# A change to a kernel

A Trainium2 kernel in Tile. Each change is traced through the code before it is run; then its result is given, and at the end why.

## The inputs

From the reference program:

~~~python
D_MODEL = 1024
BATCH = 1
SEQ = 1024
DEPTH = 1
DEC_BATCH = 1
DEC_SEQ = 1024
PAST_LEN = 128
HEAD_DIM = 64
N_HEADS_A = D_MODEL // (2 * HEAD_DIM)
N_HEADS_B = D_MODEL // (2 * HEAD_DIM)
N_KV_B = N_HEADS_B // 4
WIDTH_A = N_HEADS_A * HEAD_DIM
WIDTH_B = N_HEADS_B * HEAD_DIM
MIX_WIDTH = WIDTH_A + WIDTH_B
KV_WIDTH_B = N_KV_B * HEAD_DIM
IN_COLS = 3 * WIDTH_A + WIDTH_B + 2 * KV_WIDTH_B
IN_SPLITS = (WIDTH_A, 2 * WIDTH_A, 3 * WIDTH_A, 3 * WIDTH_A + WIDTH_B, 3 * WIDTH_A + WIDTH_B + KV_WIDTH_B)
DILATED_PATTERNS = ((128, 1), (512, 4), (2048, 16))
N_MEM = 256
N_HEADS_MEM = 4
HEAD_DIM_MEM = D_MODEL // N_HEADS_MEM
D_FF = 2816
CONV_W = 3
GRID_W = 64
ROPE_THETA = 10000.0
Q_BLOCK = 128
LN_EPS = 1e-5
RMS_EPS = 1e-6
kernel_name = 'hybrid_dilated_axial_gqa_encoder'
_first_inputs = setup_inputs
_narrow_inputs = setup_inputs
~~~

The reference program's inputs, by name, type and shape:

~~~text
x_prompt: float32 [1, 1024, 1024]
x_sample: float32 [1, 1024, 1024]
mem_prompt: float32 [1, 256, 1024]
mem_sample: float32 [1, 256, 1024]
w_in: float32 [1, 1024, 2304]
q_norm_g: float32 [1, 64]
k_norm_g: float32 [1, 64]
out_norm_a: float32 [1, 512]
out_norm_b: float32 [1, 512]
w_o: float32 [1, 1024, 1024]
ln1_g: float32 [1, 1024]
ln1_b: float32 [1, 1024]
wc_q: float32 [1, 1024, 1024]
wc_k: float32 [1, 1024, 1024]
wc_v: float32 [1, 1024, 1024]
wc_o: float32 [1, 1024, 1024]
ln2_g: float32 [1, 1024]
ln2_b: float32 [1, 1024]
w_up: float32 [1, 1024, 5632]
conv_w: float32 [1, 3, 2816]
conv_b: float32 [1, 2816]
w_down: float32 [1, 2816, 1024]
ln3_g: float32 [1, 1024]
ln3_b: float32 [1, 1024]
~~~

## The kernel

This version passes the check below. Parts that the changes do not touch are left out, as marked.

~~~python
import itertools
import math
from contextlib import ExitStack
import numpy as np
import concourse.bass as bass
import concourse.tile as tile
from concourse import mybir
F32 = mybir.dt.float32
F32R = mybir.dt.float32r
AF = mybir.ActivationFunctionType
ALU = mybir.AluOpType
X = mybir.AxisListType.X
D = 1024
T = 1024
NT = 8
NMEM = 256
DFF = 2816
NFF = DFF // 128
ALPHA = 2.0 ** 0.25
# ... lines 20 to 26 left out
def shape_constants():
    f = np.float32
    pos = np.arange(T)
# ... lines 30 to 38 left out
    ident = np.eye(128, dtype=f)
# ... lines 40 to 42 left out
    phase = np.where(cnt == 0, f(BIG), np.where(cnt == 1, f(0), -ln2)).astype(f)
    phase = phase.reshape(2, 128, 256).transpose(1, 0, 2)
    band = np.zeros((128, 3, 256), f)
    for j, (i, t0) in enumerate(((0, 0), (1, 64), (7, 768))):
        tq = 128 * i + np.arange(128)[:, None]
        m, rl = np.divmod(np.arange(256)[None, :], 64)
        r, l = np.divmod(rl, 16)
        tk = t0 + 64 * m + 4 * l + r
        band[:, j] = np.where(np.abs(tq - tk) <= 64, f(0), f(BIG))
    return {
        "tabs": np.ascontiguousarray(tabs.reshape(NT, 128, 8, 64).transpose(1, 0, 2, 3)),
        "ident": ident,
        "phase": np.ascontiguousarray(phase),
        "band": np.ascontiguousarray(band),
    }
def bcast_rows(ap, n):
    return bass.AP(tensor=ap.tensor, offset=ap.offset, ap=[[0, 128], [1, n]])
class Trunk:
    def __init__(self, ctx, tc, a, taps=None):
        self.ctx, self.tc, self.nc, self.a = ctx, tc, tc.nc, a
        self.taps = taps or {}
        nc = self.nc
        P = lambda name, bufs=1, **k: ctx.enter_context(tc.tile_pool(name=name, bufs=bufs, **k))
        self.dram = P("dram", 1, space=bass.MemoryType.DRAM)
        self.const = P("const")
        self.resid = P("resid", 2, side="right")
        self.raw = P("raw", 3, side="right")
        self.small = P("small", 4, side="right")
        self.psum = P("psum", 2, space=bass.MemoryType.PSUM)
# ... lines 72 to 77 stand in the diff
        return self.psum.tile([128, 512], F32, name="pO")
    def pB(self):
        self.flip ^= 1
        return self.pT() if self.flip else self.pO()
    def copy(self, out, in_, scale=None):
        if scale is None:
            self.nc.scalar.activation(out, in_, AF.Copy)
        else:
            self.nc.scalar.activation(out, in_, AF.Copy, scale=scale)
    def split(self, hi, lo, src):
        self.copy(hi, src)
        self.dve_mark = self.nc.vector.tensor_sub(lo, src, hi.bitcast(F32))
    def wsplit(self, hi, lo, raw, act=False, dve=False):
        nc = self.nc
        if act:
            self.copy(hi, raw)
        else:
            nc.gpsimd.tensor_scalar(hi, raw, 1.0, 0.0, op0=ALU.mult, op1=ALU.add)
        return (nc.vector if dve else nc.gpsimd).tensor_sub(lo, raw, hi.bitcast(F32))
    def mm3(self, out, sh, sl, mh, ml, start, stop):
        mm = self.nc.tensor.matmul
        mm(out, sh, mh, start=start, stop=False)
        mm(out, sh, ml, start=False, stop=False)
        mm(out, sl, mh, start=False, stop=stop)
    def dma(self, out, in_, more=False):
        with ExitStack() as es:
            for i in ([self.sp_last] if self.sp_last else []) + ([self.hold.pop(0)] if self.hold and not more else []):
                es.enter_context(self.tc.issue_after(i.ins))
            self.sp_last = self.nc.sync.dma_start(out, in_)
    def rpow(self, out, ms, _=None):
        self.nc.gpsimd.tensor_tensor(out, ms, self.neghalf[:, :1].to_broadcast(list(ms.shape)), op=ALU.pow)
    def constants(self):
        nc, a, const = self.nc, self.a, self.const
        self.ident = const.tile([128, 128], F32, name="ident")
        nc.scalar.dma_start(self.ident, a["ident"])
        self.neghalf = const.tile([128, 1], F32, name="neghalf")
        nc.vector.memset(self.neghalf, -0.5)
    def conv_constants(self):
        nc, a, const = self.nc, self.a, self.const
        cw = const.tile([128, 128], F32, name="cw")
        nc.vector.memset(cw, 0.0)
        for j in range(3):
            nc.sync.dma_start(cw[j * NFF:(j + 1) * NFF], a["conv_w"][0, j].rearrange("(f c) -> f c", c=128))
        nc.sync.dma_start(cw[3 * NFF:4 * NFF], a["conv_b"][0].rearrange("(f c) -> f c", c=128))
        p = self.pB()
        nc.tensor.transpose(p[:, :128], cw, self.ident)
        self.cwt = const.tile([128, 4, NFF], F32, name="cwt")
        nc.vector.tensor_copy(self.cwt.rearrange("p j f -> p (j f)"), p[:, :4 * NFF])
    def mem_in(self, xl):
        nc, a = self.nc, self.a
        mm = [self.resid.tile([128, 2, 2, 2, 512], F32R, name="mT", tag="res") for _ in range(2)]
        self.mT = mT = [mm[i // 2][:, i % 2] for i in range(4)]
        for i in range(4):
            m = xl.tile([128, 2, 512], F32, name="xt")
            nc.sync.dma_start(m, a["memT"][:, 2 * i:2 * i + 2])
            self.split(mT[i][:, :, 0], mT[i][:, :, 1], m)
    def cross_prep(self, G, U):
        nc, a, tc = self.nc, self.a, self.tc
        with ExitStack() as es:
            P = lambda name, bufs, side="left": es.enter_context(
                tc.tile_pool(name=name, bufs=bufs, side=side, reuse_waits="tile"))
            ev = P("cev", 8)
            wp = [P(f"cwp{i}", 1) for i in range(4)]
            kp = P("ckt", 6)
# ... lines 142 to 144 left out
            def colblock(w, dt):
                r = self.raw.tile([128, 8, 128], F32, name="raw")
                nc.sync.dma_start(r, a[w][0].rearrange("(k p) c -> p k c", p=128)[:, :, dt * 128:(dt + 1) * 128])
                return r
            def proj(w, dt, scale):
                r = colblock(w, dt)
                t = next(wp).tile([128, 2, 8, 128], F32R, name="wcs")
                self.wsplit(t[:, 0], t[:, 1], r)
                p = self.pB()
                for k in range(8):
                    mk = mT[k // 2]
                    self.mm3(p, t[:, 0, k], t[:, 1, k], mk[:, k % 2, 0], mk[:, k % 2, 1], k == 0, k == 7)
                o = kp.tile([128, 2, 512], F32R, name="kvT")
                self.copy(o[:, 0], p, scale)
                nc.vector.scalar_tensor_tensor(o[:, 1], p, scale, o[:, 0].bitcast(F32),
                                               op0=ALU.mult, op1=ALU.subtract)
                return o
            for h in range(4):
                kt, wq = [], []
                for d in range(2):
                    dt = 2 * h + d
                    kt.append(proj("wc_k", dt, -0.0625))
                    r = self.raw.tile([128, D], F32, name="raw")
                    self.marks.append(nc.sync.dma_start(r, a["wc_qT"][dt * 128:(dt + 1) * 128]))
                    t = next(wp).tile([128, 2, 1024], F32R, name="wcs")
                    self.split(t[:, 0], t[:, 1], r)
                    wq.append(t)
                for k in range(8):
                    p = self.pB()
                    c = slice(k * 128, k * 128 + 128)
                    for d in range(2):
                        self.mm3(p, wq[d][:, 0, c], wq[d][:, 1, c], kt[d][:, 0], kt[d][:, 1], d == 0, d == 1)
                    o = ev.tile([128, 512], F32, name="gev", tag="cev")
                    if k % 2:
                        self.copy(o, p)
                    else:
                        nc.vector.tensor_copy(o, p)
                    cs = slice((h % 2) * 256, (h % 2) * 256 + 256)
                    for g in range(2):
                        nc.sync.dma_start(G[g][h // 2, k, :, cs], o[:, g * 256:(g + 1) * 256])
            for h in range(4):
                vt, wo = [], []
                for d in range(2):
                    dt = 2 * h + d
                    vt.append(proj("wc_v", dt, 1.0))
                    r = self.raw.tile([128, D], F32, name="raw")
                    self.marks.append(nc.sync.dma_start(r, a["wc_o"][0, dt * 128:(dt + 1) * 128]))
                    t = next(wp).tile([128, 2, 1024], F32R, name="wcs")
                    self.wsplit(t[:, 0], t[:, 1], r)
                    wo.append(t)
                for g in range(2):
                    for mt in range(2):
                        c = slice(g * 256 + mt * 128, g * 256 + mt * 128 + 128)
                        for n in range(2):
                            ns = slice(n * 512, n * 512 + 512)
                            p = self.pB()
                            for d in range(2):
                                self.mm3(p, vt[d][:, 0, c], vt[d][:, 1, c],
                                         wo[d][:, 0, ns], wo[d][:, 1, ns], d == 0, d == 1)
                            o = ev.tile([128, 512], F32, name="uev", tag="cev")
                            if n:
                                self.copy(o, p)
                            else:
                                nc.vector.tensor_copy(o, p)
                            self.last_out = nc.sync.dma_start(U[g][n, h * 2 + mt], o)
    def transpose_to(self, t8, k0, src, n):
        nc = self.nc
        p = self.pA()
        for k in range(n):
            nc.tensor.transpose(p[:, k * 128:(k + 1) * 128], src[:, k * 128:(k + 1) * 128], self.ident)
        v = p[:, :n * 128].rearrange("p (k c) -> p k c", k=n)
        self.split(t8[:, 0, k0:k0 + n], t8[:, 1, k0:k0 + n], v)
    def wload(self, src, n=512, fast=0, kps=range(4), after=None, tiles=None):
        out = []
        for kp in kps:
            r = self.raw.tile([128, 2, n], F32, name="raw")
            with self.tc.issue_after(after.ins) if after else ExitStack():
                self.w_dma = self.nc.sync.dma_start(r, src(kp))
            t = tiles[kp] if tiles else self.wts.tile([128, 2, 2, n], F32R, name="wts")
            self.wsplit(t[:, :, 0], t[:, :, 1], r, fast > 0, fast > 1 or (fast == 1 and kp % 2 == 0))
            out.append(t)
        return out
    def gemm(self, out, t8, w, ks=range(8)):
        for k in ks:
            wk = w[k // 2]
            self.mm3(out, t8[:, 0, k], t8[:, 1, k], wk[:, k % 2, 0], wk[:, k % 2, 1], k == 0, k == 7)
    def phase_in(self, g, S, tabd):
# ... lines 232 to 234 left out
        es = ExitStack()
        P = lambda name, bufs=1, side="right": es.enter_context(
            self.tc.tile_pool(name=name, bufs=bufs, side=side, reuse_waits="tile"))
        xl, tabp, wk, vs, t1p = P("xl", 2, "left"), P("tabs"), P("rope", 2), P("vs", 3), P("t1p", 4)
        xT = []
        def x_in(ct):
            xt = xl.tile([128, 8, 128], F32, name="xt")
            t8 = self.t8.tile([128, 2, 8, 128], F32R, name="t8")
            n = 2 if g == 0 and ct == 0 else 1
            for j in range(n):
                k = slice(j * 8 // n, (j + 1) * 8 // n)
                nc.sync.dma_start(xt[:, k], xd[ct, :, k])
                if g == 0 and ct in (1, 3):
                    self.wsplit(t8[:, 0, k], t8[:, 1, k], xt[:, k])
                else:
                    self.split(t8[:, 0, k], t8[:, 1, k], xt[:, k])
            xT.append(t8)
        tabs = tabp.tile([128, NT, 8, 64], F32, name="tabs")
        def load_tabs():
# ... lines 254 to 256 left out
            with self.tc.issue_after(self.w_dma.ins):
                for j in range(0, NT, 2):
                    nc.sync.dma_start(tabs[:, j:j + 2], a["tabs"][:, j:j + 2])
            for q, gn in ((0, "q_norm_g"), (1, "k_norm_g")):
# ... lines 261 to 263 left out
                nc.gpsimd.tensor_mul(c, c, gt[:, None, :].to_broadcast([128, NT, 64]))
# ... lines 265 to 271 left out
        def rope(p, nh, ct, tab, half):
            nb = 64 // (2 * half)
            pv = p.rearrange("p (h b s e) -> p h b s e", h=nh, b=nb, s=2)
            t1 = t1p.tile([128, 512], F32, name="t1")[:, :nh * 64]
            t2 = wk.tile([128, 512], F32, name="t2")[:, :nh * 64]
# ... lines 277 to 279 left out
            tv = t2.rearrange("p (h b s e) -> p h b s e", h=nh, b=nb, s=2)
# ... lines 281 to 287 left out
        def headnorm(p, t1, nh):
            sq = wk.tile([128, 512], F32, name="t2")[:, :nh * 64]
# ... lines 290 to 294 left out
            tv = t1.rearrange("p (h e) -> p h e", h=nh)
            nc.gpsimd.tensor_mul(tv, tv, ss[:, :, None].to_broadcast([128, nh, 64]))
        def va_out(p, ct):
            v = t1p.tile([128, 512], F32, name="t1")
# ... lines 299 to 306 left out
        def qk_out(t1, n, dst, ct, perm):
# ... lines 308 to 312 left out
            if perm:
                p = p.rearrange("p (k l r) -> p k l r", l=16, r=4)
                hi, lo = [v[:, l].rearrange("p k (m r l) -> p (k m) l r", m=2, r=4) for l in range(2)]
            else:
                p = p.rearrange("p (k c) -> p k c", k=n)
                hi, lo = v[:, 0], v[:, 1]
# ... lines 319 to 321 left out
        todo = []
        for ch in range(5):
# ... lines 324 to 329 left out
            first = []
            if ch == 0:
# ... lines 332 to 339 left out
                if g == 0:
                    first = [self.pB() for _ in range(4)]
# ... lines 342 to 345 left out
                w4 = self.resid.tile([128, 4, 2, 2, 256], F32R, name="res")
# ... lines 347 to 349 left out
            for ct in range(NT):
# ... lines 351 to 361 left out
                elif ch == 3:
                    t1 = rope(p, 8, ct, 4, 16)
                    headnorm(p, t1, 8)
                    todo.append((t1, 4, S["qb"], ct, False))
                else:
                    t1 = rope(p[:, :128], 2, ct, 6, 16)
# ... lines 368 to 380 left out
    def attention(self, g, S):
        nc, a = self.nc, self.a
        es = ExitStack()
        P = lambda name, bufs=1: es.enter_context(
            self.tc.tile_pool(name=name, bufs=bufs, reuse_waits="tile"))
# ... lines 386 to 406 left out
        gain = {}
        def gain_loads():
            for nme in ("out_norm_a", "out_norm_b"):
                gain[nme] = gn.tile([128, 512], F32, name=nme)
                self.dma(gain[nme], bcast_rows(a[nme], 512))
        o1s = self.resid.tile([128, 8, 512], F32, name="res")
        o2s = self.resid.tile([128, 8, 512], F32, name="res")
# ... lines 414 to 434 left out
        def a_loads(h):
# ... lines 436 to 444 left out
            hs = slice(h * 64, h * 64 + 128)
# ... lines 446 to 452 left out
        def a_unit(h, kind, u):
            e = {}
            def qk():
# ... lines 456 to 472 left out
                for n in range(4):
                    i = 4 * u + n
                    m = phase[:, i % 2] if kind == 0 else band[:, 0 if i == 0 else (2 if i == 7 else 1)]
                    nc.vector.tensor_tensor_reduce(out=s[:, n], in0=p[:, n * 256:(n + 1) * 256], in1=m,
                                                   scale=1.0, scalar=3.0e38, op0=ALU.add, op1=ALU.min,
# ... lines 478 to 482 left out
            def tp():
                s = e["s"]
                pt = e["pt"] = ptp.tile([128, 4, 2, 128], F32, name="pta", tag="pt")
                for half in range(2):
# ... lines 487 to 490 left out
                    o = pt[:, 2 * half:2 * half + 2].rearrange("p a b c -> p (a b c)")
                    if half:
                        nc.vector.tensor_copy(o, p)
                    else:
                        self.copy(o, p)
            def pv1():
                pt = e["pt"]
                po = self.pO()
                hs = slice((h % 2) * 64, (h % 2) * 64 + 64)
                for n in range(4):
                    i = 4 * u + n
                    for j in range(2):
                        if kind == 0:
                            v = hd[h]["v1"][:, 2 * (i // 2) + j, hs]
                        else:
                            v = hd[h]["v2"][:, 7 + j if i == 0 else (9 + j if i == 7 else i - 1 + j), hs]
                        nc.tensor.matmul(po[:, n * 64:(n + 1) * 64], pt[:, n, j], v, start=j == 0, stop=j == 1)
                dst = o1s if kind == 0 else o2s
                nc.vector.tensor_copy(dst[:, 4 * u:4 * u + 4, h * 64:(h + 1) * 64],
                                      po[:, :256].rearrange("p (t e) -> p t e", t=4))
            def pv2():
                pass
            return qk, tp, pv1, pv2
        cmb = {}
        def combine_head():
            o1v = S["o1"].rearrange("(l r) c -> l r c", r=4)
            s1v = S["s1"].rearrange("(l r) c -> l r c", r=4)
# ... lines 518 to 521 left out
            nc.sync.dma_start(st1n.rearrange("p t s h -> p t (s h)"), S["s1"].rearrange("(t p) c -> p t c", p=128))
# ... lines 523 to 534 left out
        def rmsnorm(o, gn):
            self.rmsnorm(o, gn, nm.tile([128, 512], F32, name="rsq"), sm.tile([128, 1], F32, name="rss"))
        def combine(ct):
            o1 = nm.tile([128, 512], F32, name="o1n")
            nc.sync.dma_start(o1, S["o1"][ct * 128:(ct + 1) * 128])
            v1_ = o1.rearrange("p (h e) -> p h e", h=8)
            v2_ = o2s[:, ct].rearrange("p (h e) -> p h e", h=8)
            with self.tc.issue_after(self.pool_mark.ins), self.tc.issue_after(self.dve_mark.ins):
                combine_rows(ct, o1, v1_, v2_)
        def combine_rows(ct, o1, v1_, v2_):
            nc.gpsimd.tensor_mul(v1_, v1_, cmb["w1"][:, ct, :, None].to_broadcast([128, 8, 64]))
            nc.vector.tensor_mul(v2_, v2_, cmb["w2"][:, ct, :, None].to_broadcast([128, 8, 64]))
            nc.gpsimd.tensor_add(o2s[:, ct], o2s[:, ct], o1)
            rmsnorm(o2s[:, ct], gain["out_norm_a"])
        bd = {}
        def b_loads(kv):
            if kv == 0:
                bd["v"] = slot(v2p).tile([128, 8, 2, 128], F32R, name="v2")
                self.dma(bd["v"].bitcast(F32), S["vb"].rearrange("(t p) h u e -> p t h (u e)", p=128))
                bd["ob"] = self.resid.tile([128, 8, 512], F32, name="res")
            bd["ks", kv] = k_load(S["kb"], kv)
        def b_q(h):
            bd["qs", h] = q_load(S["qb"], h)
        def b_unit(cp, h, cc):
            ct = 2 * cp + cc
            key = (cp, h)
            def qk():
# ... lines 562 to 564 left out
                p = self.pA()
                for n in range(2):
                    ns = slice(n * 512, n * 512 + 512)
                    for hl in range(2):
                        nc.tensor.matmul(p[:, ns], q[:, ct * 128:(ct + 1) * 128], ks[:, hl, ns],
# ... lines 570 to 573 left out
                nc.scalar.activation(s, p, AF.Exp, bias=mn, scale=-1.0, accum_out=bd["den", key][:, cc:cc + 1])
            def tp():
                s = bd.pop(("s", ct, h))
                if cc == 0:
                    bd["pt", key] = [ptp.tile([128, 8, 2, 128], F32R, name="ptb", tag="pt") for _ in range(2)]
                hi, lo = bd["pt", key]
                for half in range(2):
                    p = self.pT()
                    for c in range(4):
                        k = half * 4 + c
                        nc.tensor.transpose(p[:, c * 128:(c + 1) * 128], s[:, k * 128:(k + 1) * 128], self.ident)
                    kk = slice(half * 4, half * 4 + 4)
                    psplit(hi[:, kk, cc], lo[:, kk, cc], p, half == 1 and (cp, h) < (3, 5))
            def pv1():
                if cc == 0:
                    return
                hl = bd.pop(("pt", key))
                po = self.pO()
# ... lines 592 to 596 left out
                self.copy(ot[:64, 1], po[64:, :256])
                nc.vector.tensor_add(ot[:64, 0], po[:64, :256], ot[:64, 1])
            def pv2():
                if cc == 0:
                    return
                ot = bd.pop(("ot", key))
                rd = sm.tile([128, 2], F32, name="rd")
                nc.vector.reciprocal(rd, bd.pop(("den", key)))
                po = self.pO()
                for c in range(2):
                    nc.tensor.transpose(po[:, c * 64:(c + 1) * 64], ot[:64, 0, c * 128:(c + 1) * 128], self.ident[:64, :64])
                ob = bd["ob"]
                nc.vector.tensor_mul(ob[:, 2 * cp:2 * cp + 2, h * 64:(h + 1) * 64],
                                     po[:, :128].rearrange("p (t e) -> p t e", t=2),
                                     rd[:, :, None].to_broadcast([128, 2, 64]))
                if h == 7 and cp < 3:
                    for c in range(2):
                        rmsnorm(ob[:, 2 * cp + c], gain["out_norm_b"])
            return qk, tp, pv1, pv2
        units, hooks = [], {}
        def at(i, f, *args):
            hooks.setdefault(i, []).append((f, args))
# ... lines 619 to 628 left out
        for ct in range(NT):
# ... lines 630 to 634 left out
        for i in range(n + 4):
            for f, args in hooks.get(i, []):
                f(*args)
# ... lines 638 to 645 left out
        es.close()
        return o2s, bd["ob"]
    def rmsnorm(self, o, gn, sq, ss):
        nc = self.nc
        nc.scalar.activation(sq, o, AF.Square, accum_out=ss)
        nc.vector.tensor_scalar(ss, ss, 1.0 / 512, RMS_EPS, op0=ALU.mult, op1=ALU.add)
        self.rpow(ss, ss)
        nc.vector.scalar_tensor_tensor(o, o, ss, gn, op0=ALU.mult, op1=ALU.mult)
    def ln_load(self, i):
        nc, a = self.nc, self.a
        g = self.lnp.tile([128, D], F32, name="lng")
        b = self.lnp.tile([128, D], F32, name="lnb")
        nc.sync.dma_start(g, bcast_rows(a[f"ln{i}_g"], D))
        nc.sync.dma_start(b, bcast_rows(a[f"ln{i}_b"], D))
        return g, b
    def layernorm(self, y, gb, cut=0):
        nc = self.nc
        mv = self.small.tile([128, 2], F32, name="bmv")
        rs = self.small.tile([128, 2], F32, name="brs")
        st = self.small.tile([128, 2, 6], F32, name="bst")
        for j in range(2):
            nc.vector.bn_stats(st[:, j], y[:, j * 512:(j + 1) * 512])
        nc.vector.bn_aggr(mv, st)
        nc.vector.tensor_scalar_add(rs[:, 0:1], mv[:, 1:2], LN_EPS)
        self.rpow(rs[:, 0:1], rs[:, 0:1])
        l, r = slice(0, cut), slice(cut, D)
        if cut:
            nc.vector.scalar_tensor_tensor(y[:, l], y[:, l], mv[:, 0:1], gb[0][:, l],
                                           op0=ALU.subtract, op1=ALU.mult)
        nc.vector.tensor_scalar(rs[:, 1:2], mv[:, 0:1], rs[:, 0:1], -1.0, op0=ALU.mult, op1=ALU.mult)
        nc.scalar.activation(y[:, r], y[:, r], AF.Identity, bias=rs[:, 1:2], scale=rs[:, 0:1])
        last = nc.gpsimd.tensor_mul(y[:, r], y[:, r], gb[0][:, r])
        if cut:
            last = nc.gpsimd.tensor_add(y[:, r], y[:, r], gb[1][:, r])
            nc.vector.scalar_tensor_tensor(y[:, l], y[:, l], rs[:, 0:1], gb[1][:, l], op0=ALU.mult, op1=ALU.add)
# ... lines 681 to 692 stand in the diff
        self.dma(gain, bcast_rows(a["out_norm_b"], 512))
        gb = self.ln_load(1)
# ... lines 695 to 701 stand in the diff
            self.transpose_to(t8, 4, ob[:, ct], 4)
            mT.append(t8)
        for ct in range(2):
            m_t(ct)
# ... lines 706 to 717 stand in the diff
                p = self.pB()
                self.gemm(p, mT[ct], w)
                nc.vector.scalar_tensor_tensor(yt(ct)[:, ns], xr, ALPHA, p, op0=ALU.mult, op1=ALU.add)
# ... lines 721 to 743 stand in the diff
                f(*args)
        pT = [[], []]
        for n in range(2):
            w = self.wload(lambda kp: G[g][n, 2 * kp:2 * kp + 2].rearrange("k p c -> p k c"), fast=1)
            for ct in range(NT):
                if ct % 2 == 0:
                    pp = self.t8.tile([128, 2, 2, 4, 128], F32R, name="t8")
                    pT[n] += [pp[:, 0], pp[:, 1]]
                p = self.pB()
# ... lines 753 to 759 stand in the diff
                    nc.scalar.activation(s[:, js], p[:, js], AF.Exp, bias=mn[:, j:j + 1], scale=-1.0,
                                         accum_out=den[:, j:j + 1])
                nc.vector.reciprocal(den, den)
                sv = s.rearrange("p (h k) -> p h k", h=2)
                nc.gpsimd.tensor_mul(sv, sv, den[:, :, None].to_broadcast([128, 2, 256]))
                drain(1)
                todo.append((self.transpose_to, (pT[n][ct], 0, s, 4)))
        for n in range(2):
            ns = slice(n * 512, n * 512 + 512)
            w = self.wload(lambda kp: U[g][n, 2 * kp:2 * kp + 2].rearrange("k p c -> p k c"), fast=1)
            for ct in range(NT):
                p = self.pB()
                for k in range(8):
                    t = pT[k // 4][ct]
                    self.mm3(p, t[:, 0, k % 4], t[:, 1, k % 4], w[k // 2][:, k % 2, 0], w[k // 2][:, k % 2, 1],
                             k == 0, k == 7)
                v = yt(ct)[:, ns]
                nc.vector.scalar_tensor_tensor(v, v, ALPHA, p, op0=ALU.mult, op1=ALU.add)
# ... lines 778 to 872 stand in the diff
        self.constants()
        dt = lambda name, shape: self.dram.tile(shape, F32, name=name)
        G = [dt(f"G{g}", [2, 8, 128, 512]) for g in range(2)]
        U = [dt(f"U{g}", [2, 8, 128, 512]) for g in range(2)]
        tabd = dt("tabd", [128, NT, 8, 64])
        stages = stages or ("in", "prep", "att", "mid", "ffn")
        dumps = {"G0": G[0], "U0": U[0]}
        for g in range(2):
            S = {"qa": dt(f"qa{g}", [128, 2, 4, T]), "ka": dt(f"ka{g}", [128, 2, 4, T]),
                 "va": dt(f"va{g}", [T, 512]), "vc": dt(f"vc{g}", [T, 512]), "vb": dt(f"vb{g}", [T, 2, 2, 64]),
                 "qb": dt(f"qb{g}", [128, 2, 4, T]), "kb": dt(f"kb{g}", [128, 2, 1, T]),
                 "o1": dt(f"o1{g}", [T, 512]), "s1": dt(f"s1{g}", [T, 16])}
            dumps.update({k + str(g): v for k, v in S.items()})
            def gemm_pools(es, n8):
                P = lambda name, bufs, side="left": es.enter_context(
# ... lines 888 to 895 stand in the diff
                    self.phase_in(g, S, tabd)
            if g == 0 and "prep" in stages:
                self.cross_prep(G, U)
            if "att" in stages:
                o2s, ob = self.attention(g, S)
                if "oa" in self.taps:
# ... lines 902 to 912 stand in the diff
            if k in dumps:
                nc.sync.dma_start(v, dumps[k])
def trunk(tc, aps, taps=None, stages=None):
    with ExitStack() as ctx:
        Trunk(ctx, tc, aps, taps).run(stages)
_INS = ["x_prompt", "x_sample", "mem_prompt", "mem_sample", "w_in", "q_norm_g", "k_norm_g", "out_norm_a", "out_norm_b",
        "w_o", "ln1_g", "ln1_b", "wc_q", "wc_k", "wc_v", "wc_o", "ln2_g", "ln2_b", "w_up", "conv_w", "conv_b",
        "w_down", "ln3_g", "ln3_b"]
# ... lines 921 to 927 stand in the diff
        arrays[f"xT{g}"] = np.ascontiguousarray(arrays[n].reshape(NT, 128, 8, 128).transpose(0, 3, 2, 1))
    mem = np.concatenate([arrays["mem_prompt"][0], arrays["mem_sample"][0]], 0)
    arrays["memT"] = np.ascontiguousarray(mem.reshape(512, 8, 128).transpose(2, 1, 0))
    arrays["wc_qT"] = np.ascontiguousarray(arrays["wc_q"][0].T)
    aps = {n: nc.dram_tensor(n, v.shape, mybir.dt.from_np(v.dtype), kind="ExternalInput").ap()
           for n, v in arrays.items()}
    for i in range(2):
        aps[f"out{i}"] = nc.dram_tensor(f"out{i}", (T, D), F32, kind="ExternalOutput").ap()
    with tile.TileContext(nc, schedule_with_timeline_sim=True) as tc:
        trunk(tc, aps)
    r = _run(nc, [arrays], core_ids=[0])
    return tuple(np.asarray(r.results[0][f"out{i}"]).reshape(1, T, D) for i in range(2))
~~~

## The check

Each version is built for the chip and then run in the instruction-level simulator with its race detector on. The run must end, and the outputs must be finite and agree with the reference within bounds. A version can fail by a data race, a semaphore race, a deadlock, NaN or inf, wrong values, a read of memory that it has not written, or a refusal by the build. The simulator fills memory that was never written with NaN and refuses most reads of bytes that still belong to an earlier tile. Tile gives a tile its slot at its first write; tiles of one tag take their slots in the order in which the code first writes them, while other ready work may be reordered; a deadlock over slots is found when the kernel is built.

## Change 1, to the kernel above

~~~diff
--- before.py
+++ after.py
@@ -72,6 +72,8 @@
         self.flip = 0
     def pA(self):
         return self.psum.tile([128, 1024], F32, name="pS")
+    def wtile(self, name="cs"):
+        return self.wk.tile([128, 512], F32, name=name)
     def pT(self):
         return self.psum.tile([128, 512], F32, name="pT")
     def pO(self):
@@ -681,12 +683,13 @@
         else:
             nc.vector.tensor_add(y, y, gb[1])
         return last
-    def phase_mid(self, g, S, o2s, ob, G, U):
+    def phase_mid(self, g, S, o2s, ob, G, U, yD):
         nc, a = self.nc, self.a
         es = ExitStack()
         P = lambda name, bufs=1: es.enter_context(
             self.tc.tile_pool(name=name, bufs=bufs, side="right", reuse_waits="tile"))
-        wk = P("mid", 2)
+        self.lnp = P("lnp")
+        wtile = self.wtile
         x = a["x_prompt" if g == 0 else "x_sample"][0]
         w_o = a["w_o"][0].rearrange("(k p) c -> p k c", p=128)
         gain = self.raw.tile([128, 512], F32, name="raw")
@@ -695,7 +698,7 @@
         mT = []
         def m_t(ct):
             if ct >= NT - 2:
-                self.rmsnorm(ob[:, ct], gain, wk.tile([128, 512], F32, name="cs"),
+                self.rmsnorm(ob[:, ct], gain, wtile(),
                              self.small.tile([128, 1], F32, name="rss"))
             t8 = self.t8.tile([128, 2, 8, 128], F32R, name="t8")
             self.transpose_to(t8, 0, o2s[:, ct], 4)
@@ -706,12 +709,12 @@
         y = [self.resid.tile([128, 4, D], F32, name="res") for _ in range(2)]
         yt = lambda ct: y[ct // 4][:, ct % 4]
         x1T = []
-        late = []
+        after = []
         for n in range(2):
             ns = slice(n * 512, n * 512 + 512)
             w = self.wload(lambda kp: w_o[:, 2 * kp:2 * kp + 2, ns], fast=0, after=self.sp_last)
             for ct in range(NT):
-                xr = wk.tile([128, 512], F32, name="xr")
+                xr = wtile("xr")
                 nc.sync.dma_start(xr, x[ct * 128:(ct + 1) * 128, ns])
                 if len(mT) < NT:
                     m_t(len(mT))
@@ -721,23 +724,53 @@
                 if n == 1:
                     self.layernorm(yt(ct), gb)
                     x1T.append(self.t8.tile([128, 2, 8, 128], F32R, name="t8"))
-                    late.append(ct)
-                    if len(late) > 2:
-                        c = late.pop(0)
+                    after.append(ct)
+                    if len(after) > 2:
+                        c = after.pop(0)
                         self.transpose_to(x1T[c], 0, yt(c), 8)
         gb = self.ln_load(2)
-        x2T = []
-        def x2t(x2, ct):
-            c = slice((ct % 4) * 128, (ct % 4) * 128 + 128)
-            for j in range(2):
-                p = self.pB()
-                for k in range(4):
-                    nc.tensor.transpose(p[:, k * 128:(k + 1) * 128],
-                                        yt(ct)[:, (4 * j + k) * 128:(4 * j + k + 1) * 128], self.ident)
-                for i in range(2):
-                    self.split(x2[2 * j + i][:, :, 0, c], x2[2 * j + i][:, :, 1, c],
-                               p[:, i * 256:(i + 1) * 256].rearrange("p (k c) -> p k c", k=2))
-        todo = [(self.transpose_to, (x1T[c], 0, yt(c), 8)) for c in late]
+        bt = {}
+        def btile(i):
+            bt[i] = [self.t8.tile([128, 4, 512], F32R, name="t8") for _ in range(2)]
+        def block(i, j, src):
+            c = slice(j * 128, j * 128 + 128)
+            self.split(bt[i][0][:, :, c], bt[i][1][:, :, c], src.rearrange("p (k t) -> p k t", k=4))
+        quarter = {1: (0, 0), 2: (1, 0), 3: (1, 1)}
+        rawq = lambda r, o, j: yt(2 * j + o)[:, r * 512:(r + 1) * 512]
+        def sums(j):
+            add, sub = [(nc.vector if j == 3 else nc.gpsimd).__getattribute__(o) for o in ("tensor_add", "tensor_sub")]
+            b11, b21, b12, b22 = rawq(0, 0, j), rawq(1, 0, j), rawq(0, 1, j), rawq(1, 1, j)
+            t3, t2, t1, t4 = [wtile(n) for n in ("cs", "xr", "cs", "xr")]
+            sub(t3, b22, b12)
+            add(t2, t3, b11)
+            sub(t1, b12, b11)
+            sub(t4, b21, t2)
+            for i, t in ((6, t2), (7, t3), (5, t1), (4, t4)):
+                block(i, j, t)
+        def late(j):
+            btile(j)
+            for b in range(j):
+                block(j, b, rawq(*quarter[j], b))
+        def x2t(ct, p=None):
+            p = self.pA() if p is None else p
+            for k in range(8):
+                nc.tensor.transpose(p[:, k * 128:(k + 1) * 128], yt(ct)[:, k * 128:(k + 1) * 128], self.ident)
+            self.copy(yt(ct)[:, :512], p[:, :512])
+            (nc.vector.tensor_copy if ct > 5 else self.copy)(yt(ct)[:, 512:], p[:, 512:])
+            j = ct // 2
+            if ct % 2 == 0:
+                if 0 < j < 3:
+                    late(j)
+                return
+            if j == 0:
+                for i in (6, 7, 5, 4):
+                    btile(i)
+            if j:
+                block(1, j, rawq(0, 0, j))
+            sums(j)
+            for i in range(2, j + 1):
+                block(i, j, rawq(*quarter[i], j))
+        todo = [(self.transpose_to, (x1T[c], 0, yt(c), 8)) for c in after]
         def drain(keep):
             while len(todo) > keep:
                 f, args = todo.pop(0)
@@ -753,7 +786,7 @@
                 self.gemm(p, x1T[ct], w)
                 mn = self.small.tile([128, 2], F32, name="cmn")
                 nc.vector.tensor_reduce(mn, p.rearrange("p (h k) -> p h k", h=2), axis=X, op=ALU.min)
-                s = wk.tile([128, 512], F32, name="cs")
+                s = wtile()
                 den = self.small.tile([128, 2], F32, name="cden")
                 for j in range(2):
                     js = slice(j * 256, j * 256 + 256)
@@ -778,95 +811,192 @@
                 if n == 0:
                     drain(0)
                 else:
-                    if ct % 4 == 0:
-                        x2T.append([self.t8.tile([128, 2, 2, 512], F32R, name="t8") for _ in range(4)])
-                    self.last_ln = self.layernorm(yt(ct), gb, 800 if ct == NT - 1 else 0)
+                    self.layernorm(yt(ct), gb, 800 if ct == NT - 1 else 0)
+                    nc.sync.dma_start(yD[ct], yt(ct))
                     drain(1)
-                    todo.append((x2t, (x2T[-1], ct)))
+                    todo.append((x2t, (ct,)))
+        late(3)
         es.close()
-        return y, x2T, todo
-    def phase_ffn(self, g, y, x2T, todo, out):
+        return bt, todo
+    def ffn_up(self, B, todo, hD):
         nc, a = self.nc, self.a
         es = ExitStack()
         P = lambda name, bufs=1: es.enter_context(
             self.tc.tile_pool(name=name, bufs=bufs, side="right", reuse_waits="tile"))
-        wk = P("ffn", 2)
+        dp = P("ffd", 2)
         w_up = a["w_up"][0].rearrange("(k p) c -> p k c", p=128)
-        w_down = a["w_down"][0]
+        ORDER = (6, 1, 7, 5, 2, 4, 3)
+        spare = []
+        def granule():
+            if not spare:
+                t = self.wts.tile([128, 2, 2, 4, 128], F32R, name="wts")
+                spare.extend([t[:, 0], t[:, 1]])
+            return spare.pop(0)
+        def weights(f):
+            raw = []
+            for col in (f * 128, DFF + f * 128):
+                r = self.raw.tile([128, 8, 128], F32, name="raw")
+                nc.sync.dma_start(r, w_up[:, :, col:col + 128])
+                raw.append(r)
+            a11, a12, a21, a22 = raw[0][:, :4], raw[0][:, 4:], raw[1][:, :4], raw[1][:, 4:]
+            s1, s2, s3, s4 = [self.wtile(n).rearrange("p (k c) -> p k c", k=4) for n in ("cs", "xr", "cs", "xr")]
+            nc.gpsimd.tensor_add(s1, a21, a22)
+            nc.gpsimd.tensor_sub(s2, s1, a11)
+            nc.gpsimd.tensor_sub(s3, a11, a21)
+            nc.gpsimd.tensor_sub(s4, a12, s2)
+            w = {}
+            for i, src in zip(ORDER, (s2, a11, s3, s1, a12, a22, s4)):
+                w[i] = granule()
+                self.wsplit(w[i][:, 0], w[i][:, 1], src, True, i in (6, 7, 5, 3))
+            return w
+        class Tile_:
+            pass
+        def begin(f):
+            e = Tile_()
+            e.w = ready.pop(0)
+            u = self.resid.tile([128, 4096], F32, name="res") if f < 2 else sets[f % 2]
+            if f < 2:
+                sets.append(u)
+            e.c, e.v = u[:, :T], u[:, T:2 * T]
+            e.s1, e.u2, e.u3 = [u[:, 2 * T + 512 * i:2 * T + 512 * i + 512] for i in range(3)]
+            if f == 0:
+                pair.extend([self.pA(), self.pA()])
+            p = pair[f] if f < 2 else self.pA()
+            e.bank = {1: p[:, :512], 6: p[:, 512:], 7: self.pT(), 5: self.pO()}
+            for i, j in ((2, 1), (4, 7), (3, 5)):
+                e.bank[i] = e.bank[j]
+            return e
+        sets, pair = [], []
+        def prod(e, i, hf=None):
+            cs = slice(0, 512) if hf is None else slice(256 * hf, 256 * hf + 256)
+            w, b, p = e.w[i], B[i], e.bank[i][:, cs]
+            for k in range(4):
+                for x, l in ((0, 0), (0, 1), (1, 0)):
+                    nc.tensor.matmul(p, w[:, x, k], b[l][:, k, cs], start=i in (1, 6, 7, 5) and k + x + l == 0,
+                                     stop=k == 3 and x == 1, skip_group_check=True)
+            q = lambda t: t[:, cs].rearrange("p (j t) -> p j t", t=128)
+            js = slice(0, 4) if hf is None else slice(2 * hf, 2 * hf + 2)
+            half = lambda t, o: t.rearrange("p (j o t) -> p j o t", j=4, o=2)[:, js, o]
+            add = nc.vector.tensor_add
+            if i == 1:
+                self.copy(e.s1[:, cs], p)
+                add(e.u2[:, cs], e.s1[:, cs], e.bank[6][:, cs])
+            elif i == 7:
+                add(e.u3[:, cs], e.u2[:, cs], p)
+            elif i == 5:
+                add(half(e.v, 1), q(e.u3), q(e.bank[5]))
+            elif i == 2:
+                self.copy(half(e.c, 0), q(e.bank[2]))
+            elif i == 4:
+                add(half(e.v, 0), q(e.u2), q(e.bank[4]))
+            elif i == 3:
+                add(half(e.c, 1), q(e.u2), q(e.bank[3]))
+        def end(e, f):
+            c, v = e.c, e.v
+            d = dp.tile([128, T], F32, name="d")
+            cw = lambda j: self.cwt[:, j, f:f + 1]
+            nc.scalar.activation(d, c, AF.Identity, bias=cw(3), scale=cw(1))
+            nc.vector.scalar_tensor_tensor(d[:, 1:], c[:, :T - 1], cw(0), d[:, 1:], op0=ALU.mult, op1=ALU.add)
+            nc.vector.scalar_tensor_tensor(d[:, :T - 1], c[:, 1:], cw(2), d[:, :T - 1], op0=ALU.mult, op1=ALU.add)
+            nc.scalar.activation(d, d, AF.Gelu)
+            nc.vector.tensor_mul(d, d, v)
+            nc.sync.dma_start(hD[f], d)
+        def x2t():
+            if todo:
+                fn, args = todo.pop(0)
+                fn(*args, pair[1])
+        self.hs, self.wd = [], []
+        last = None
+        ready = [weights(0)]
+        for f in range(NFF):
+            e = begin(f)
+            if f == 0:
+                for i in ORDER:
+                    prod(e, i, 0)
+                    if i in (1, 4):
+                        x2t()
+                ready.append(weights(1))
+                for i in ORDER:
+                    prod(e, i, 1)
+            else:
+                for i in ORDER:
+                    prod(e, i)
+                    if last and i == 7:
+                        end(*last)
+                    if i == 5 and f < NFF - 1:
+                        ready.append(weights(f + 1))
+                    if f == NFF - 1 and i in (7, 5, 2):
+                        self.h_in(hD)
+                        if i != 2:
+                            self.wd_in(0)
+            last = (e, f)
+        end(*last)
+        es.close()
+    def h_in(self, hD):
+        f = len(self.hs)
+        r = self.raw.tile([128, T], F32, name="raw")
+        self.nc.sync.dma_start(r, hD[f])
+        h = self.t8.tile([128, 2, T], F32R, name="t8")
+        self.split(h[:, 0], h[:, 1], r)
+        self.hs.append(h)
+    def wd_in(self, n):
+        f = 2 * len(self.wd)
+        r = self.raw.tile([128, 2, 512], F32, name="raw")
+        self.nc.sync.dma_start(r, self.a["w_down"][0][f * 128:(f + 2) * 128, n * 512:(n + 1) * 512]
+                               .rearrange("(j p) c -> p j c", p=128))
+        t = self.wts.tile([128, 2, 2, 512], F32R, name="wts")
+        self.wsplit(t[:, :, 0], t[:, :, 1], r)
+        self.wd.append(t)
+    def ffn_down(self, B, yD, hD, out):
+        nc, a = self.nc, self.a
+        es = ExitStack()
+        self.lnp = es.enter_context(self.tc.tile_pool(name="lnp", bufs=1, side="right", reuse_waits="tile"))
         gb = self.ln_load(3)
+        y = [self.resid.tile([128, 4, D], F32, name="res") for _ in range(2)]
+        for i in range(2):
+            nc.sync.dma_start(y[i], yD[4 * i:4 * i + 4].rearrange("c p d -> p c d"))
         yt = lambda ct: y[ct // 4][:, ct % 4]
-        def up_w(f, col):
-            r = self.raw.tile([128, 8, 128], F32, name="raw")
-            nc.sync.dma_start(r, w_up[:, :, col:col + 128])
-            t = self.wts.tile([128, 2, 8, 128], F32R, name="wts")
-            if f == 0:
-                self.wsplit(t[:, 0], t[:, 1], r, True, True)
+        K0 = 12
+        hs = self.hs
+        def mm(p, f, ct, w, start, stop):
+            cs = slice(ct * 128, ct * 128 + 128)
+            h, t = hs[f], w[f // 2]
+            self.mm3(p, h[:, 0, cs], h[:, 1, cs], t[:, f % 2, 0], t[:, f % 2, 1], start, stop)
+        def evac(p, ct, n, first):
+            v = yt(ct)[:, n * 512:(n + 1) * 512]
+            if first:
+                nc.vector.scalar_tensor_tensor(v, v, ALPHA, p, op0=ALU.mult, op1=ALU.add)
             else:
-                with self.tc.issue_after(self.last_ln.ins) if f == 1 else ExitStack():
-                    self.wsplit(t[:, 0], t[:, 1], r)
-            return t
-        def up(p, t, hfs):
-            for k in range(8):
-                for w, l in ((0, 0), (0, 1), (1, 0)):
-                    for hf in hfs:
-                        nc.tensor.matmul(p[:, hf * 512:(hf + 1) * 512], t[:, w, k], x2T[hf][k // 2][:, k % 2, l],
-                                         start=k == 0 and w == 0 and l == 0, stop=k == 7 and w == 1)
-        def ff_tile(f):
-            tg, tv = up_w(f, f * 128), up_w(f, DFF + f * 128)
-            pg, pv = self.pA(), self.pA()
-            if f == 0:
-                up(pg, tg, (0,))
-                up(pv, tv, (0,))
-                for fn, args in todo:
-                    fn(*args)
-                up(pg, tg, (1,))
-                up(pv, tv, (1,))
-            else:
-                up(pg, tg, (0, 1))
-            c = wk.tile([128, T], F32, name="c")
-            cw = lambda j: self.cwt[:, j, f:f + 1]
-            nc.scalar.activation(c, pg, AF.Identity, bias=cw(3), scale=cw(1))
-            nc.vector.scalar_tensor_tensor(c[:, 1:], pg[:, :T - 1], cw(0), c[:, 1:], op0=ALU.mult, op1=ALU.add)
-            nc.vector.scalar_tensor_tensor(c[:, :T - 1], pg[:, 1:], cw(2), c[:, :T - 1], op0=ALU.mult, op1=ALU.add)
-            nc.scalar.activation(c, c, AF.Gelu)
-            if f:
-                up(pv, tv, (0, 1))
-            nc.vector.tensor_mul(c, c, pv)
-            h = self.t8.tile([128, 2, T], F32R, name="t8")
-            self.split(h[:, 0], h[:, 1], c)
-            return h
-        def down_w(f):
-            r = self.raw.tile([128, D], F32, name="raw")
-            nc.sync.dma_start(r, w_down[f * 128:(f + 1) * 128])
-            t = self.wts.tile([128, 2, D], F32R, name="wts")
-            self.wsplit(t[:, 0], t[:, 1], r)
-            return t
-        def down(f0, hs):
-            ws = [down_w(f0 + j) for j in range(len(hs))]
-            e = len(hs) - 1
+                nc.vector.tensor_add(v, v, p)
+        for lo, hi, n in ((0, K0, 0), (0, K0, 1), (K0, NFF, 0)):
+            bank = []
+            for _ in range(2):
+                p = self.pA()
+                bank += [p[:, :512], p[:, 512:], self.pT(), self.pO()]
+            if (lo, n) != (0, 0):
+                self.wd = [None] * (lo // 2)
+            for f in range(lo, hi):
+                if f % 2 == 0 and f // 2 >= len(self.wd):
+                    self.wd_in(n)
+                if n == 0:
+                    while len(hs) <= f:
+                        self.h_in(hD)
+                elif len(hs) < NFF:
+                    self.h_in(hD)
+                for ct in range(NT):
+                    mm(bank[ct], f, ct, self.wd, f == lo, f == hi - 1)
             for ct in range(NT):
-                cs = slice(ct * 128, ct * 128 + 128)
-                for n in range(2):
-                    ns = slice(n * 512, n * 512 + 512)
-                    p = self.pB()
-                    for j, h in enumerate(hs):
-                        self.mm3(p, h[:, 0, cs], h[:, 1, cs], ws[j][:, 0, ns], ws[j][:, 1, ns], j == 0, j == e)
-                    v = yt(ct)[:, ns]
-                    if f0 == 0:
-                        nc.vector.scalar_tensor_tensor(v, v, ALPHA, p, op0=ALU.mult, op1=ALU.add)
-                    else:
-                        nc.vector.tensor_add(v, v, p)
-                if f0 + e == NFF - 1:
-                    self.layernorm(yt(ct), gb, 896 if ct >= NT - 2 else 0)
-                    nc.sync.dma_start(out[ct * 128:(ct + 1) * 128], yt(ct))
-        hs = []
-        for f in range(0, NFF, 2):
-            new = [ff_tile(f), ff_tile(f + 1)]
-            if f and f < NFF - 2:
-                down(f - 2, hs)
-                hs = []
-            hs += new
-        down(NFF - 4, hs)
+                evac(bank[ct], ct, n, lo == 0)
+        self.wd = [None] * (K0 // 2)
+        for f in range(K0, NFF, 2):
+            self.wd_in(1)
+        for ct in range(NT):
+            p = self.pB()
+            for f in range(K0, NFF):
+                mm(p, f, ct, self.wd, f == K0, f == NFF - 1)
+            evac(p, ct, 1, False)
+            self.layernorm(yt(ct), gb, 896 if ct >= NT - 2 else 0)
+            nc.sync.dma_start(out[ct * 128:(ct + 1) * 128], yt(ct))
         es.close()
     def run(self, stages=None):
         nc, tc, a = self.nc, self.tc, self.a
@@ -888,8 +1018,8 @@
                     tc.tile_pool(name=name, bufs=bufs, side=side, reuse_waits="tile"))
                 self.wts = P("wts", 6)
                 self.t8 = P("t8", n8)
-                if n8 == 12:
-                    self.lnp = P("lnp", 1, "right")
+                if n8 == 14:
+                    self.wk = P("wk", 2, "right")
             with ExitStack() as es:
                 gemm_pools(es, 8)
                 if "in" in stages:
@@ -902,11 +1032,13 @@
                     nc.sync.dma_start(self.taps["oa"].rearrange("(t p) c -> p t c", p=128), o2s)
                     nc.sync.dma_start(self.taps["ob"].rearrange("(t p) c -> p t c", p=128), ob)
             with ExitStack() as es:
-                gemm_pools(es, 12)
+                gemm_pools(es, 14)
                 if "mid" in stages:
-                    y, x2T, todo = self.phase_mid(g, S, o2s, ob, G, U)
+                    yD, hD = dt(f"yD{g}", [NT, 128, D]), dt(f"hD{g}", [NFF, 128, T])
+                    B, todo = self.phase_mid(g, S, o2s, ob, G, U, yD)
                 if "ffn" in stages:
-                    self.phase_ffn(g, y, x2T, todo, a["out0" if g == 0 else "out1"])
+                    self.ffn_up(B, todo, hD)
+                    self.ffn_down(B, yD, hD, a["out0" if g == 0 else "out1"])
             if stages[-1] != "ffn":
                 break
         for k, v in self.taps.items():
@@ -921,7 +1053,7 @@
 def kernel(**inputs):
     import concourse.bacc as _bacc
     from concourse.bass_utils import run_bass_kernel_spmd as _run
-    nc = _bacc.Bacc("TRN2", target_bir_lowering=False, num_devices=1)
+    nc = _bacc.Bacc("TRN2", target_bir_lowering=False, num_devices=1, dynamic_dma_scratch_size=1024)
     arrays = {n: np.ascontiguousarray(inputs[n]) for n in _INS}
     arrays.update(shape_constants())
     for g, n in enumerate(("x_prompt", "x_sample")):
~~~

### Trace

1. Hunks in order.
 - `wtile`: a [128,512] tile from `self.wk`, tags `cs`/`xr`.
 - `phase_mid`: opens `lnp` itself and drops pool `mid`; gains `yD`. `late` becomes `after`.
 - New `btile`, `block`, `sums`, `late`, `x2t`: 14 `t8` tiles `bt[1..7]`, in-place transposes of `y`.
 - Tail of mid: stores `yD[ct]`, calls `late(3)`.
 - `ffn_up`: seven products per f, wts granules, resid scratch, `hD`.
 - `h_in`, `wd_in`, `ffn_down`: reload from `hD`/`yD`, all eight PSUM banks.
 - `run`: `t8` 14, `wk` on the right, two DRAM tiles; scratch 1024.

2. Is the algebra right? t3=b22-b12, t2=t3+b11, t1=b12-b11, t4=b21-t2. Weights: s1=a21+a22, s2=s1-a11, s3=a11-a21, s4=a12-s2, matched by `zip(ORDER, (s2, a11, s3, s1, a12, a22, s4))`. Then u2=P1+P6 and u3=u2+P7. c11 is P1+P2 in one bank. c12=u2+(P5+P3). c21=u3+P4, written as u2+(P7+P4), because t4 has the opposite sign to the usual form. c22=u3+P5, read before P3 joins bank 5. ORDER 6,1,7,5,2,4,3 places each read before the second product. These are the exact four blocks.

3. PSUM bits: `start=i in (1, 6, 7, 5) and k + x + l == 0`, so P2, P4 and P3 add onto banks 1, 7 and 5. The Trainium skill's PSUM page says a first matmul clears bits over the whole bank and leaves the data. At f=0, half 1 starts after every product of half 0, so the clear hits a finished group. P1 and P6 sit in separate banks (`p[:, :512]`, `p[:, 512:]`). `x2t` writes only `pair[1]`, not the open banks. Each vector add has one PSUM input, since s1 was first copied to SBUF.

4. Are all blocks of `bt` written before use? `drain(1)` precedes the append, so at ct=7 `x2t(5)` runs and items 6 and 7 remain. `bt[6,7,5,4]` get block j in `sums(j)`. `bt[1]`: block 0 in `late(1)` at ct=2, then 1, 2, 3. `bt[2]`: blocks 0,1 in `late(2)` at ct=4, then 2,3. `bt[3]`: blocks 0..2 in `late(3)`, 3 in `x2t(7)`. Half 0 at f=0 reads columns 0:256, blocks 0 and 1, all ready. `x2t(6)` and `x2t(7)` follow products 1 and 4 of half 0, before half 1 needs block 3. The sources are transposed tiles: `late(3)` reads `yt(1)`, `yt(3)`, `yt(5)`.

5. t8 slots, 14. The U gemms hold 8 `pp` tiles, leaving 6. `x2t(1)` runs at ct=3, after ct 0..3 have finished with four `pp` tiles: 10 available for 8. `late(1)` at ct=4 brings the need to 10. `late(2)` at ct=6 needs 12, and ct=5's gemm makes 12 available. `late(3)` needs 14 after all gemms. No gemm depends on `bt`, so no cycle.

6. wts slots, 6, two granules each. f=0 uses 4 tiles with one spare; `weights(1)` uses that spare plus 3 tiles, which is 7. Could the seventh wait for ever? It needs the tile with granules 6 and 1 of f=0, last read by products 6 and 1 of half 1. Those stand later in the code but need nothing from `weights(1)`, and ready work may move ahead of the waiting first write. At f=1, tiles 5..7 are live and 8..11 are wanted; tile 5 holds granules 1 and 7, finished before `i == 5`. At f=21 the spare is consumed, leaving no stray half tile. Closed.

7. resid, 2 slots. `u` at f=0 is first written by product 1's copy to s1; y[0]'s last readers are in `late(3)` or earlier. `u` at f=1 takes y[1] after `x2t(7)`, inside f=0. Layout 2·1024+3·512=3584 fits 4096. `sets[f % 2]` at f=2 reuses f=0's buffer, whose `end` ran in f=1 after product 7. `ffn_down`'s y follows both `u` tiles.

8. wk: `sums` has t3,t1 in `cs` and t2,t4 in `xr`, two live per two slots; `weights` likewise. All are consumed by splits before the next round.

9. `ffn_down`. Pass one: `wd` has two entries, fills to 6, hs to 12. Pass two loads one h per f: h12 and h13 fill slots 13 and 14; at f=2 h14 takes h0's slot, last read at f=0; at f=9 h21 takes h7's. Pass three starts `wd` as six None and loads f=12. The last loop has five tiles for n=1. h12..h21 remain resident. Evacuation applies ALPHA exactly once per half (`lo == 0`). Pass banks: 2·(2+1+1)=8, all of PSUM, waiting on earlier evacuations.

10. Early t8 loads: `h_in` at f=21 follows product 7, when `bt[6]`, `bt[1]`, `bt[7]` free six slots for three tiles. `hD[0..2]` were stored long before, and DRAM tiles are tracked like G. The store to `yD[ct]` reads `yt(ct)` before `x2t` overwrites it, a tracked order on one tile.

11. Space in bytes per partition. resid 32768, raw 12288, wts 49152, t8 114688, wk 8192, lnp or ffd 8192: 225280. Visible const: 512+32+512+352=1408. Visible small, padded to 32: four of rss, bmv, brs, cmn, cden at 32 and bst at 64, 4·224=896. Sum 227584. With 224 KiB active and scratch lowered to 1024 the limit is about 228,200, leaving about 600. The default 16 KiB scratch would refuse it, but `dynamic_dma_scratch_size=1024` comes in the same diff. Left-out lines may add a few small tiles, so the margin is narrow. All printed DMAs go from sync or scalar; the Trainium skill's DMA page gives the descriptor rings only to the GpSimd path, so the small scratch starves nothing printed.

12. Names and pool order: `wk` opens in `gemm_pools` before `lnp` and outlives it, so deferred `x2t` may still call `wtile`. `lnp`, `ffd`, `lnp` open and close in turn on the right. `self.last_ln` has no reader left. GpSimd operands in `sums` and `weights` are all SBUF.

13. Weighing: no fault found. The riskiest new access is the f=0 start, where `bt` is completed by `x2t` under running products; `prod(e, i, 0)` reads only columns 0:256, which closes it. The remaining risk is the margin of about 600 bytes and the seventh wts tile. Forecast: it passes.

Verdict before the run: it passes the check (chance of passing: 77 in 100).

### Result

The version passed the check. It also gave the right result on a Trainium2 chip.

## Why change 1 passed

A near version deadlocked:

~~~text
DeadlockException: Deadlock detected!
Tile wk_7712 (needed by I-7713, InstDMACopy from kernel.py::716) is waiting for a slot of tag 'wk' (without tag= or offset=, a tile's tag is its name) of pool 'wk' (bufs=4); all of that tag's slots are held by wk_7540, wk_7583, wk_7626, wk_7669.
Tile lng_8280 (needed by I-8282, InstDMACopy from kernel.py::658) is waiting for a slot of tag 'lng' (without tag= or offset=, a tile's tag is its name) of pool 'lnp' (bufs=1); all of that tag's slots are held by lng_7484.
[cut]
~~~

From that version to this one (the hunks that bear on the fault; 9 others are left out):

~~~diff
--- before.py
+++ after.py
@@ -73,4 +73,6 @@
     def pA(self):
         return self.psum.tile([128, 1024], F32, name="pS")
+    def wtile(self, name="cs"):
+        return self.wk.tile([128, 512], F32, name=name)
     def pT(self):
         return self.psum.tile([128, 512], F32, name="pT")
@@ -688,5 +690,5 @@
             self.tc.tile_pool(name=name, bufs=bufs, side="right", reuse_waits="tile"))
         self.lnp = P("lnp")
-        wtile = lambda: self.wk.tile([128, 512], F32, name="wk")
+        wtile = self.wtile
         x = a["x_prompt" if g == 0 else "x_sample"][0]
         w_o = a["w_o"][0].rearrange("(k p) c -> p k c", p=128)
@@ -708,10 +710,10 @@
         yt = lambda ct: y[ct // 4][:, ct % 4]
         x1T = []
-        late = []
+        after = []
         for n in range(2):
             ns = slice(n * 512, n * 512 + 512)
             w = self.wload(lambda kp: w_o[:, 2 * kp:2 * kp + 2, ns], fast=0, after=self.sp_last)
             for ct in range(NT):
-                xr = wtile()
+                xr = wtile("xr")
                 nc.sync.dma_start(xr, x[ct * 128:(ct + 1) * 128, ns])
                 if len(mT) < NT:
@@ -1013,5 +1020,5 @@
                 self.t8 = P("t8", n8)
                 if n8 == 14:
-                    self.wk = P("wk", 4, "right")
+                    self.wk = P("wk", 2, "right")
             with ExitStack() as es:
                 gemm_pools(es, 8)
~~~

The easiest place to break is the first output-projection loop of `phase_mid`. `resid` has two slots, held on entry by `o2s` and `ob`. The release of `xr` comes from the `scalar_tensor_tensor` that writes `yt(ct)`, whose first write needs a `resid` slot. Those slots come free only after `m_t(7)`, which runs at ct=5. `m_t(6)` and `m_t(7)` each take a scratch tile for the rmsnorm.

In the near version both kinds came from one tag, `name="wk"`, with `P("wk", 4, "right")`. The message shows four held tiles 43 ids apart and the fifth wanted by a DMA. By the hunk's line numbers, `kernel.py::716` is the `xr` load, so the held tiles are `xr` for ct 0 to 3, and `xr` for ct=4 waits. The scratch of `m_t(6)` is first written after it in the same tag, so it cannot pass it, and the ring closes. `lng_8280` waiting on `lng_7484` is a consequence: the layernorm never runs.

Here `wtile("xr")` and the default `cs` are separate tags of two slots. `xr` may stall after two tiles, but `m_t` takes `cs`, finishes, and frees `o2s` and `ob`. `P("wk", 2, "right")` over two tags keeps the same four tiles of space. The kernel before change 1 had the same separation in pool `mid`. The rule is the first-write order of tiles of one tag, from the check's text and the message.

The trace in hindsight. But the deciding risk was not traced: step 8 covers `wk` only for `sums` and `weights`, leaving out the `xr` loads, the rmsnorm scratch of `m_t` and the softmax tile. Step 7 follows `resid` from `y` to `u`, not from `o2s` and `ob` to `y`. Step 13 ranks the f=0 start riskiest, while the near version failed, in its build, at the `xr` load. The pass settles the open doubts on the narrow margin in step 11, which rested partly on left-out lines, and on the seventh `wts` tile in step 6. The recounts of t8 (8, 10, 12, 14), wts and 227584 bytes hold.

To carry over. When scratch tiles of different roles are moved into one pool, check for each tag whether a tile held until a later release is followed, in the same tag, by a tile which that release needs; separate tags break that ring without more space.
